# A change to a kernel

A Trainium2 kernel in raw Bass. Each change is traced through the code before it is run; then its result is given, and at the end why.

## The inputs

From the reference program:

~~~python
D_MODEL = 1024
BATCH = 1
SEQ = 256
DEPTH = 1
CONV_DIM = 512
CONV_WIDTH = 31
GLA_HEADS = 4
GLA_DK = 128
GLA_DV = 256
GLA_LOWRANK = 16
GLA_TAU = 16.0
GLA_CHUNK = 64
QK_DIM = GLA_HEADS * GLA_DK
V_DIM = GLA_HEADS * GLA_DV
N_BRANCH = 2
N_GROUPS = 4
EXPERTS_PER_GROUP = 8
N_EXPERTS = N_GROUPS * EXPERTS_PER_GROUP
TOP_K = 2
D_EXPERT = 512
EPS = 1e-6
N_MOD = 6
IN_SIZES = (2 * CONV_DIM, QK_DIM, QK_DIM, V_DIM, V_DIM, GLA_LOWRANK, N_BRANCH * D_MODEL)
IN_DIM = 2 * CONV_DIM + 2 * QK_DIM + 2 * V_DIM + GLA_LOWRANK + N_BRANCH * D_MODEL
ATTN_GROUPS = ((128, 1), (512, 4), (2048, 16))
N_ATTN_GROUPS = len(ATTN_GROUPS)
HEADS_PER_GROUP = 6
ATTN_HEADS = N_ATTN_GROUPS * HEADS_PER_GROUP
HEAD_DIM = 64
ATTN_WIDTH = ATTN_HEADS * HEAD_DIM
ATTN_OUT_WIDTH = HEADS_PER_GROUP * HEAD_DIM
REL_BUCKETS = 32
REL_MAX_DISTANCE = 2048
POOL_WINDOWS = (2, 4, 8, 16)
POOL_WIDTH = D_MODEL
POOL_GROUP = POOL_WIDTH // len(POOL_WINDOWS)
SSD_INNER = D_MODEL
SSD_HEAD_DIM = 64
def setup_inputs(seed=0):
    out = dict(first_inputs(seed))
    for name, value in second_inputs(seed + 1).items():
        if name != "x":
            out[name + "_2"] = value
    return out
def setup_inputs(seed=0):
    import zlib
    import numpy as np
    out = dict(_drawn_inputs(seed))
    spreads = {}
    factors = {'g_norm1': 3.339,
     'b_dw': 8.0,
     'g_conv_ln': 6.402,
     'b_conv_ln': 8.0,
     'b_conv_pw': 8.0,
     'b_a2': 8.0,
     'g_gla_norm': 6.684,
     'g_norm2': 2.878,
     'b_router_g': 8.0,
     'b_router_e': 8.0,
     'rel_bias_2': 7.733,
     'ln1_g_2': 3.582,
     'b_gate_2': 8.0,
     'ssd_conv_b_2': 4.74,
     'ssd_norm_w_2': 6.52,
     'ln2_g_2': 4.694,
     'ffn_conv_b_2': 4.837,
     'final_g_2': 25.873,
     'ssd_d_2': 49.206}
    for name, (base, spread) in spreads.items():
        noise = np.random.default_rng([zlib.crc32(name.encode()), seed]).standard_normal(out[name].shape)
        drawn = base * np.exp(spread * noise) if base else spread * noise
        out[name] = __import__('jax').numpy.asarray(drawn.astype(out[name].dtype))
    for name, factor in factors.items():
        out[name] = (out[name] * factor).astype(out[name].dtype)
    return out
~~~

## The kernel

This version passes the check below. Parts that the changes do not touch are left out, as marked.

~~~python
from contextlib import ExitStack
import concourse.bass as bass
from concourse import mybir
import numpy as np
F32 = mybir.dt.float32
F32R = mybir.dt.float32r
U32 = mybir.dt.uint32
ALU = mybir.AluOpType
ACT = mybir.ActivationFunctionType
AX = mybir.AxisListType.X
P = 128
S = 256
# ... lines 13 to 15 left out
NS = 3
SLOT = 2048
NU = 4
UNIT = 1024
WIDE = 4096
# ... lines 21 to 30 left out
CONSTS = [("ident", 128), ("ones", 128), ("sel", 6), ("u128", 128), ("before", 128), ("invcnt", 4 * 256), ("iota", 64), ("down4", 4)]
CONSTS1 = [("u64", 128), ("masks", 7 * 128), ("oh", 3 * 384)]
CAP = 32
def spans(table):
    at, out = 0, {}
# ... lines 36 to 45 left out
def constants():
    c = np.zeros((P, NCONST), np.float32)
    def put(name, v):
        at, n = CONST_AT[name]
        c[:v.shape[0], at:at + n] = v
    i = np.arange(P)
    put("ident", np.eye(P))
    put("ones", np.ones((P, P)))
    le = i[:, None] <= i[None, :]
    same = i[:, None] // 64 == i[None, :] // 64
    put("u64", (le & same) / 16.0)
    put("u128", le * 1.0)
# ... lines 58 to 62 left out
    put("masks", np.concatenate(ms, 1) * 1.0)
    t = np.arange(S) + 1
    put("invcnt", np.broadcast_to(np.concatenate([1.0 / np.minimum(t, w) for w in WINDOWS]), (P, 4 * S)))
    dist = 255 - np.arange(384)
    nf = np.maximum(dist, 1).astype(np.float32)
    large = 16 + (np.log(nf / np.float32(16)) / np.float32(np.log(2048 / 16)) * np.float32(16)).astype(np.int32)
    bucket = np.where(dist < 16, np.maximum(dist, 0), np.minimum(large, 31))
    oh = np.zeros((33, 3, 384))
    for g, (w, dil) in enumerate(((128, 1), (512, 4), (2048, 16))):
        ok = (dist >= 0) & (dist <= w) & (dist % dil == 0)
        oh[bucket[ok], g, np.arange(384)[ok]] = 1.0
        oh[32, g, ~ok] = -1e30
# ... lines 75 to 81 stand in the diff
    def __init__(self, name):
        self.name, self.sem, self.at, self.count = name, None, {}, 0
    def up(self, label=None, by=1):
        self.count += by
        self.at[label] = self.count
        return self.sem, by
    def __getitem__(self, label):
        return self.sem, self.at.get(label, 1)
    def now(self):
        return self.sem, self.count
class Blank:
    def skip(self, *a, **k):
# ... lines 94 to 105 left out
def build(nc, T, out, scratch):
    ctx = ExitStack()
    with ctx:
# ... lines 109 to 112 left out
        ARENA = 40870
        FINE = 12288
        arena = ctx.enter_context(nc.sbuf_tensor("arena", [P, ARENA], F32))
        with nc.sbuf_tensor("fine1", [P, FINE], F32R) as fine1:
            pass
        with nc.sbuf_tensor("above", [P, FINE], F32) as above:
            pass
        fine2 = ctx.enter_context(nc.sbuf_tensor("fine2", [P, FINE], F32R))
        idxb = ctx.enter_context(nc.sbuf_tensor("idxb", [P, 17], U32))
# ... lines 122 to 125 left out
        def flat(v):
            names = "abcd"[:len(v.shape) - 1]
            return v.rearrange(f"p {' '.join(names)} -> p ({' '.join(names)})")
        top = [0]
        def buf(n, *shape, at=None):
            if at is None:
                at = top[0]
                top[0] += n
            assert at + n <= ARENA, (at, n)
            v = arena[:, at:at + n]
            return shaped(v, *shape) if shape else v
# ... lines 137 to 140 left out
        ring = [buf(SLOT) for _ in range(NS)]
        xbase = top[0]
# ... lines 143 to 155 left out
        aacc_at = top[0]
        aacc = buf(1024, 2, 512)
        base = top[0]
        sq = shaped(flat(xT), 8, 256)
        consts1_at = top[0]
# ... lines 161 to 163 left out
        q_at = top[0]
# ... lines 165 to 170 left out
        early_at = ARENA - 3 * WIDE
        assert top[0] <= early_at
        St = buf(3072, 3, 4, 256, at=early_at)
        qb = buf(1024, 4, 256, at=early_at + 3072)
        top[0] = early_at + WIDE
# ... lines 176 to 180 left out
        attn = buf(1024, 2, 4, 128, at=xbase)
        kdT = buf(1024, 2, 4, 128, at=xbase + 1024)
        a1 = tmpm[:, 0:256]
        oh = shaped(flat(u)[:, 0:1152], 3, 384)
        rep = shaped(scr[:, 0:1152], 3, 384)
        lgT = shaped(scr[:, 2048:3072], 2, 512)
        lx = shaped(scr[:, 3072:4096], 2, 512)
        *es, eb, qe, ke = (scr[:, 1024 * i:1024 * i + 1024] for i in range(5))
        qf, kf, bf = flat(q), flat(kk), flat(bcs)
        dec = small[:, 0:16]
        dec3 = shaped(dec, 4, 4)
        ss = small[:, 16:24]
        rs = small[:, 24:32]
        on = shaped(scr[:, 1024:3072], 2, 1024)
        junk = tmpm[:, 256:512]
        mu = tmpm[:, 0:256]
# ... lines 197 to 203 stand in the diff
            return consts[:, at:at + n] if at < NCONST0 else consts1[:, at - NCONST0:at - NCONST0 + n]
        ident, ones, u128, before = (const(n) for n in ("ident", "ones", "u128", "before"))
        invcnt = shaped(const("invcnt"), 4, 256)
        iota = const("iota")
        down4 = const("down4")
        sel = const("sel")
        eps = col("eps")
        u64 = const("u64")
        masks = shaped(const("masks"), 7, 128).bitcast(U32)
        rtab, wa2 = col("rtab", 0, 18), col("w_a2", 0, 512)
        wr = shaped(col("w_r", 0, 288), 8, 36)
        wa1 = shaped(col("w_a1", 0, 128), 8, 16)
        wdt = shaped(col("w_dt", 0, 128), 8, 16)
        top[0] = base
        lgc = buf(256)
        rt = shaped(buf(256), 2, P)
        gm, wg, mx, oh4, t4, ex, sel8, m8, oi, o1, o2, om, ws, tmp = (rt[:, :, a:a + n] for a, n in (
            (0, 1), (1, 1), (2, 1), (4, 4), (8, 4), (12, 4), (16, 8), (24, 8), (32, 2), (40, 8), (48, 8), (56, 8), (64, 8), (72, 32)))
        comb = buf(64, 2, 32)
        mask = buf(64, 2, 32)
        rank = buf(64, 2, 32)
# ... lines 225 to 246 stand in the diff
        merged = u
        dtx = buf(32)
        dtt = buf(192)
        dx, dl, da, dcs, dd = (dtt[:, 32 * i:32 * i + 32] for i in range(5))
        an = dtt[:, 160:176]
        gate_b = [buf(2048, 8, 256) for _ in range(2)]
        zs = buf(2048, 8, 256)
        p0 = buf(8 * 264, 8, 264)
        base2 = top[0]
        q2 = buf(2304, 9, 256)
        k2 = buf(2304, 9, 256)
# ... lines 258 to 266 left out
        top[0] = base2
        over = top[0]
        top[0] = over + 768
        p1, p2 = (buf(8 * 264, 8, 264) for _ in range(2))
        pd = buf(2048, 8, 256)
        py = shaped(flat(p0)[:, 0:2048], 8, 256)
        xb = buf(12 * 259, 12, 259)
        xc = buf(3072, 12, 256)
        top[0] = over
# ... lines 276 to 279 left out
        ys = shaped(flat(xb)[:, 0:2048], 8, 256)
# ... lines 281 to 283 left out
        assert top[0] <= over + 768 + 2 * 2112 + 2048
        top[0] = base2
# ... lines 286 to 292 left out
        pieces, at_piece, loads, load_at = [], {}, [], {}
        def add_load(name, src, kt, n):
            slot = len(loads) % NS
            load_at[name] = len(loads)
# ... lines 297 to 313 left out
        add_pieces("w_out", T["w_out"][0], 0, 1024)
        LOADS1, PIECES1 = len(loads), len(pieces)
# ... lines 316 to 334 left out
        w_down = [add_load(("down", i), down[256 * i:256 * i + 256, :].rearrange("(t p) n -> p t n", p=P), 2, 1024)
                  for i in range(11)]
        fines = (fine1, fine2)
        x_hi = [shaped(f[:, 0:2048], 8, 256) for f in fines]
        x_lo = [shaped(f[:, 2048:4096], 8, 256) for f in fines]
        w_parts = [[[f[:, 4096 + UNIT * (2 * i + j):4096 + UNIT * (2 * i + j) + UNIT] for j in range(2)] for i in range(NU)]
                   for f in fines]
        FACTOR = dict(q="u1", k="u1", gt="u1", a="u1", r="u1", v="u1", gates="u1", gla_o="og", w_out="merged1",
                      q2="u2", k2="u2", v2="u2", pool="u2", z="u2", gate0="u2", xbc="u2", gate1="u2", gate2="u2",
                      w_b="py", w_c="ys", w_o="merged2", up="u3")
        FIRST = dict(u1="q", og="gla_o", merged1="w_out", u2="q2", py="w_b", ys="w_c", merged2="w_o", u3="up")
        BEFORE = dict(og=("gates", 7), merged1=("gla_o", 3), py=("gate2", 3), ys=("w_b", 3), merged2=("w_c", 3), u3=("w_o", 3))
# ... lines 347 to 358 stand in the diff
            n = 12 * quad + i
            return n % NW, wides[n % NW].rearrange("p (e t n) -> p e t n", e=2, t=4 if i < 8 else 2), n
        def general_of(e0, i):
            n = 96 + 3 * e0 + i
            kt, cs = ((8, 512), (8, 512), (4, 1024))[i]
            at = GENERAL[n % NG]
            return at, shaped(wides[at], kt, cs), n
        x_in, consts_in, cols_in, consts1_in, oh_in = (signal(n) for n in ("x_in", "consts_in", "cols_in", "consts1_in", "oh_in"))
        consts_late, cols_late = signal("consts_late"), signal("cols_late")
        row_out, rep_out, toep_in, final_in = (signal(n) for n in ("bias_row_out", "bias_rows_out", "toep_in", "final_row_in"))
        out_written = [signal(f"out_written{i}") for i in range(4)]
        ada_in = [signal(f"ada_in{i}") for i in range(9)]
        ring_in = [signal(f"ring_in{i}") for i in range(NS)]
        wide_in = [signal(f"wide_in{i}") for i in range(NW)]
        general_in = [signal(f"general_in{i}") for i in range(NW)]
        h_in, ada_row_v, normed, scaled_v, x_lo_v, w_lo_v, out_v = (signal(n) for n in (
            "h_in", "ada_rows_by_vector", "normed", "scaled_by_vector", "x_lo", "w_lo_by_vector", "pieces_out_by_vector"))
        mod_out, logit, cum, decay_v, masked, states_out, conv, lnorm_v, o_norm, og_out = (signal(n) for n in (
            "mod_out", "decay_logits", "cumulated", "decay_by_vector", "masked", "states_out", "conv_taps",
            "layer_norm_by_vector", "o_normed", "o_gated"))
        route, gathered, hid_v, expert_v, general_v, moe_h = (signal(n) for n in (
# ... lines 380 to 387 left out
        rep_on, softplus, decay_a, kd_out, lnorm_a, o_sq, o_norm_a, act_on = (signal(n) for n in (
# ... lines 389 to 396 left out
        x_turned, norm_sum, ada_sum, ada_mod, rep_made, products_of, small_made, scores, kd_turned, states, ln_sum, o_made, on_turned, conv_out = (
            signal(n) for n in ("x_turned", "norm_sum", "ada_sum", "ada_mod", "bias_rows_made", "products", "decay_in", "scores", "kd_turned",
# ... lines 399 to 410 left out
        def lo_done(n, half):
            return w_lo_v[n, half]
        def out_of(name):
            return out_v if name in ON_VECTOR else out_a
        def ada_slot(f):
# ... lines 416 to 421 left out
            return (f - 24) % 3, ada_slots2[(f - 24) % 3], f - 3 if f >= 27 else None
# ... lines 423 to 438 left out
        def tensor_program(e):
# ... lines 440 to 460 left out
            def make_first(p, half, bank):
                name, ph = FACTOR[p.name], int(p.n >= PIECES1)
# ... lines 463 to 472 left out
                if half:
                    for kt in range(KT):
                        e.wait_ge(*x_lo_v[name, "tile", kt])
# ... lines 476 to 478 left out
            def make(half_at):
                p, half = pieces[half_at // 2], half_at % 2
                ph = int(p.n >= PIECES1)
# ... lines 482 to 493 left out
                if first:
                    e.wait_ge(*x_lo_v[FACTOR[p.name], half])
# ... lines 496 to 508 left out
            def advance(name, n):
                for _ in range(n):
                    assert pieces[state["split"] // 2].name == name, (pieces[state["split"] // 2].name, name)
# ... lines 512 to 543 left out
            def norm(i, squares=sq):
# ... lines 545 to 551 left out
                ins.then_inc(*norm_sum.up(i))
# ... lines 553 to 616 left out
            for li in range(7):
# ... lines 618 to 635 left out
                if li == 4:
                    ada_sums(10)
                    bank = misc(route, "bias")
# ... lines 639 to 685 left out
            e.wait_ge(*conv["taps"])
# ... lines 687 to 705 left out
            e.wait_ge(*act_on["conv"])
            for m0 in range(0, 8, 2):
                bank = misc(out_v, ("pw", m0))
                if m0 % 4 == 0:
                    e.wait_ge(*ring_in[load_at["pw", m0 // 4] % NS]["pw", m0 // 4])
# ... lines 711 to 716 left out
            bank = misc(route, "bias row")
            e.wait_ge(*route["bias"])
# ... lines 719 to 727 left out
            advance("w_out", 2)
            ada_sums(15)
            advance("w_out", 2)
            flush()
            bank = misc(rstd_a, 1)
            raw = misc(route, "columns")
            def raw_logits(pair):
                e.wait_ge(*out_v["w_out", pair])
# ... lines 736 to 745 left out
            e.wait_ge(*route["wr"])
# ... lines 747 to 751 left out
            sum_squares(6, False).then_inc(*norm_sum.up(1))
# ... lines 753 to 763 left out
            bank = take(1, route, "count")
            spin(4, bank)
            e.wait_ge(*route["mask"])
            e.wait_ge(*consts_late[0])
            e.matmul(bank[:, 0:64], before, flat(mask), start=True, stop=False, skip_group_check=True)
            e.matmul(bank[:, 32:64], ones, mask[:, 0, :], start=False, stop=True, skip_group_check=True).then_inc(*router.up("ranks"))
            def gather_tokens(quad, gs=(0, 1)):
                for g in gs:
                    bank = take(2 + g, gathered, (quad, g))
                    for j in range(4):
                        k = 4 * g + j
                        for tc in range(2):
                            ins = e.matmul(bank[:, j * P:j * P + P], uT[:, tc, k * P:k * P + P],
# ... lines 777 to 779 left out
            e.wait_ge(*route["hot", 0])
# ... lines 781 to 783 left out
            for quad in range(8):
                i = quad % 2
                if quad == 4:
                    e.wait_ge(*route["flag"])
                    reg = e.alloc_register()
                    e.reg_load(reg, idxb[0:1, 16:17])
# ... lines 790 to 809 left out
                if quad == 0:
                    ada_to_mod(2, bank=4)
                    e.wait_ge(*route["hot"])
# ... lines 813 to 823 left out
                ob = [take(2 + n, (expert_a, expert_v)[n], ("ye", quad)) for n in range(2)]
                e.wait_ge(*hidT_out[quad])
                if quad == 7:
                    for k in range(4):
                        s, _, n = wide_of(quad, 8 + k)
                        slot = shaped(wides[s], 4, 1024)
# ... lines 830 to 850 left out
                for m in range(8):
                    if quad == 0 and m % 2 == 0:
                        take(4 + m // 2, moe_h, m + 1)
                    if m == 0:
                        e.wait_ge(*expert_a["ye", quad])
                    if m == 4:
                        e.wait_ge(*expert_v["ye", quad])
                    if quad == m == 0:
                        e.wait_ge(*mod_out[2])
                    ins = e.matmul(banks[4 + m // 2][:, (m % 2) * 256:(m % 2) * 256 + 256], ye[:, i, m * P:m * P + P],
                                   sendT[:, i, :], start=quad == 0 and m % 2 == 0, stop=quad == 7, skip_group_check=True)
                    if quad == 7 and m % 2 and m < 7:
                        ins.then_inc(*sent.up(("end", m)))
                ins.then_inc(*sent.up(quad))
            with e.If_ne(reg, 0):
# ... lines 866 to 871 stand in the diff
                ins.then_inc(*general_t.up("combT"))
                e.wait_ge(*general_v["combT"])
                for e0 in range(0, NE, 2):
                    bank = banks[1 + e0 // 2 % 3]
                    if e0 >= 6:
                        e.wait_ge(*general_v["combB", e0 - 6])
                    for j in range(2):
                        ins = e.matmul(bank[:, j * 256:j * 256 + 256], ident[0:32, e0 + j:e0 + j + 1].to_broadcast([32, P]),
                                       combT[0:32, :], start=True, stop=True)
                    ins.then_inc(*general_t.up(("combB", e0)))
                e.wait_ge(*general_v["combB", NE - 2])
                e.wait_ge(*general_v["u"])
                for x in range(NE):
# ... lines 885 to 889 left out
                    for g in range(2):
                        for wn in range(2):
                            bank = banks[2 * g + wn]
                            if x:
                                e.wait_ge(*(general_a["silu", x - 1, g] if wn == 0 else general_v["mul", x - 1, g]))
# ... lines 895 to 902 left out
                    e.wait_ge(*general_v["hid", x, 1])
# ... lines 904 to 909 left out
                e.wait_ge(*general_v["hid", NE - 1, 1])
# ... lines 911 to 922 left out
            e.wait_ge(*ring_in[load_at["v8"] % NS]["v8"])
# ... lines 924 to 1008 left out
            for m0 in range(0, 8, 2):
                bank = misc(out_v, ("w_a", m0))
                if m0 % 4 == 0:
                    e.wait_ge(*ring_in[load_at["w_a", m0 // 4] % NS]["w_a", m0 // 4])
# ... lines 1013 to 1018 left out
            e.wait_ge(*ring_in[load_at["pool_w"] % NS]["pool_w"])
# ... lines 1020 to 1151 left out
        def vector_program(e):
# ... lines 1153 to 1155 left out
            def ts(o, a, s_1, f1, s_2=None, f2=None):
                if f2 is None:
                    return e.tensor_scalar(o, a, s_1, None, f1)
                return e.tensor_scalar(o, a, s_1, s_2, f1, f2)
# ... lines 1160 to 1178 left out
            def move_out(p):
# ... lines 1180 to 1186 left out
                elif p.name == "gla_o":
# ... lines 1188 to 1194 left out
                elif p.name == "w_out":
# ... lines 1196 to 1200 left out
                elif p.name == "k2":
# ... lines 1202 to 1204 left out
                elif p.name == "w_b":
# ... lines 1206 to 1208 left out
                elif p.name == "w_c":
# ... lines 1210 to 1212 left out
                elif p.name == "w_o":
# ... lines 1214 to 1216 left out
                elif p.name == "up":
# ... lines 1218 to 1221 left out
                    for j, m in enumerate(ms):
                        ins = ts(cv[i][:, j, :], pads[i][:, j, 0:256], col("ffn_conv_w_2", 3 * m), ALU.mult, col("ffn_conv_b_2", m),
# ... lines 1224 to 1240 left out
            def low_half():
                at = state["split"]
                p, half = pieces[at // 2], at % 2
                hi, lo = (x[:, 0:4 * p.width] for x in w_parts[int(p.n >= PIECES1)][at % NU])
                e.wait_ge(*w_hi_a[p.n, half])
                tt(lo, flat(p.slot[:, 4 * half:4 * half + 4, :]), hi.bitcast(F32), ALU.subtract).then_inc(*w_lo_v.up((p.n, half)))
                state["split"] += 1
                flush(NU - 1)
            def advance(name, n):
                for _ in range(2 * n):
                    assert pieces[state["split"] // 2].name == name, (pieces[state["split"] // 2].name, name)
# ... lines 1252 to 1256 left out
            def x_low(name, src, g):
                at = slice(4 * g, 4 * g + 4)
                ph = int(at_piece[FIRST[name], 0] >= PIECES1)
                e.wait_ge(*x_hi_a[name, g])
                tt(x_lo[ph][:, at, :], src[:, at, :], x_hi[ph][:, at, :].bitcast(F32), ALU.subtract).then_inc(*x_lo_v.up((name, g)))
# ... lines 1262 to 1281 left out
            def norm_split(i, name, g_col):
                ph = int(at_piece[FIRST[name], 0] >= PIECES1)
                for k in range(KT):
# ... lines 1285 to 1287 left out
                    ins.then_inc(*x_lo_v.up((name, "tile", k)))
# ... lines 1289 to 1298 left out
            def scale(k):
                if k % 4 == 0:
                    e.wait_ge(*normed[0, k // 4])
                ts(u[:, k, :], sq[:, k, :], am[:, k:k + 1], ALU.mult, mod[:, k:k + 1], ALU.add).then_inc(*scaled_v.up((0, k)))
            def rest(k):
                e.wait_ge(*scaled_v[0, k])
                e.wait_ge(*x_hi_a["u1", "tile", k])
                tt(x_lo[0][:, k, :], u[:, k, :], x_hi[0][:, k, :].bitcast(F32), ALU.subtract).then_inc(*x_lo_v.up(("u1", "tile", k)))
# ... lines 1307 to 1357 left out
            def factors(li):
# ... lines 1359 to 1361 left out
                late, early = (slice(m, 2 * m), slice(0, m)) if li else (slice(0, 2 * m), slice(0, 2 * m))
# ... lines 1363 to 1368 left out
                tt(ko[:, :, early], kt[:, :, early], et[:, :, early], ALU.mult).then_inc(*decay_v.up(("k", li)))
            def conv_taps():
                e.wait_ge(*out_v["a", 1])
                e.wait_ge(*fills["zp"])
                for m in range(4):
                    ts(cacc[:, m, :], zp[:, m, 0:256], col("w_dw", m * 31), ALU.mult, col("b_dw", m), ALU.add).then_inc(
                        *conv.up((m, 0)))
                yield
                for j in range(1, 31):
                    for m in range(4):
                        e.wait_ge(*conv[m, j - 1])
                        stt(cacc[:, m, :], zp[:, m, j:j + 256], col("w_dw", m * 31 + j), cacc[:, m, :], ALU.mult, ALU.add).then_inc(
                            *conv.up((m, j) if j < 30 or m < 3 else "taps"))
# ... lines 1382 to 1385 left out
            for li in range(7):
# ... lines 1387 to 1407 left out
                if li == STATES_AT:
# ... lines 1409 to 1412 left out
                    tt(flat(qb), qf, eb, ALU.mult).then_inc(*decay_v.up("qb"))
# ... lines 1414 to 1432 left out
                if li == 4:
                    e.wait_ge(*router["bias"])
                    rb = col("router_b")[0:36, :]
                    tt(rb, bank_of(route, "bias")[0:36, 0:1], rb, ALU.add).then_inc(*route.up("bias"))
                    tt(wr, wr, spread(am[:, 8:16], 36), ALU.mult).then_inc(*route.up("wr"))
# ... lines 1438 to 1440 left out
            ts(mu, bank_of(lnorm_v, "mu")[:, 0:256], 1.0 / 512, ALU.mult).then_inc(*lnorm_v.up("mu"))
# ... lines 1442 to 1447 left out
            for tc in range(2):
                for j in range(2):
                    ins = ts(on[:, tc, j * 256:j * 256 + 256], bank_of(o_norm, (tc, 0))[:, j * 256:j * 256 + 256],
# ... lines 1451 to 1456 left out
            for tc in range(2):
                for g in range(2):
                    e.wait_ge(*on_turned[tc, g])
                    e.wait_ge(*act_on["r", g])
# ... lines 1461 to 1465 left out
            e.wait_ge(*act_on["gates", 1])
            for m0 in range(0, 8, 2):
# ... lines 1468 to 1475 left out
                elif m0 < 6:
                    x_low("og", r, m0 // 2 - 1)
            e.wait_ge(*act_on["gates", 3])
            e.wait_ge(*out_v["pw", 6])
            e.wait_ge(*router["bias row"])
            e.tensor_copy(bias_row, bank_of(route, "bias row")[:, 0:36]).then_inc(*route.up("bias row"))
            advance("gla_o", 3)
            advance("w_out", 1)
# ... lines 1484 to 1486 left out
            advance("w_out", 3)
            flush()
            e.wait_ge(*out_v["w_out", 3])
# ... lines 1490 to 1492 left out
            def step(ins, label=None):
                ins.then_inc(*route.up(label))
                e.wait_ge(*route.now())
# ... lines 1496 to 1506 left out
            e.wait_ge(*route["bias row"])
            raw = bank_of(route, "columns")
            logits = shaped(lgc[:, 0:72], 2, 36)
            stt(logits[:, 0, :], raw[:, 0:36], rstd_of[:, 0:1], bias_row, ALU.mult, ALU.add).then_inc(*route.up())
            step(stt(logits[:, 1, :], raw[:, 36:72], rstd_of[:, 1:2], bias_row, ALU.mult, ALU.add), "columns")
            l4, le = logits[:, :, 0:4], logits[:, :, 4:36]
            step(e.reduce_max(gm[:, :, 0], l4, AX))
            tt(ex, l4, over(gm, 4), ALU.subtract).then_inc(*route.up("ex"))
            step(tt(oh4, l4, over(gm, 4), ALU.is_equal))
            step(tt(t4, oh4, repeat(down4, 2), ALU.mult))
            step(e.reduce_max(mx[:, :, 0], t4, AX))
            step(tt(oh4, t4, over(mx, 4), ALU.is_equal))
            step(tt(groups(tmp), groups(le), over(oh4, 4, 8), ALU.mult), "logits")
            step(e.reduce_sum(sel8, tmp.rearrange("p t (g e) -> p t e g", g=4), AX))
            e.max(m8[:, 0, :], sel8[:, 0, :]).then_inc(*route.up())
            step(e.max(m8[:, 1, :], sel8[:, 1, :]))
            for tc in range(2):
                ins = e.max_index(idxb[:, 8 * tc:8 * tc + 8], m8[:, tc, :], sel8[:, tc, :]).then_inc(*route.up("best"))
            tt(ws[:, :, 0:1], m8[:, :, 1:2], m8[:, :, 0:1], ALU.subtract).then_inc(*route.up("gap"))
            e.wait_ge(*route["best"])
            step(e.tensor_copy(oi, shaped(idxb[:, 0:16], 2, 8)[:, :, 0:2]))
            tt(o1, repeat(iota[:, 0:8], 2), over(oi[:, :, 0:1], 8), ALU.is_equal).then_inc(*route.up())
            step(tt(o2, repeat(iota[:, 0:8], 2), over(oi[:, :, 1:2], 8), ALU.is_equal))
            step(tt(om, o1, o2, ALU.add))
            tt(groups(mask), over(oh4, 4, 8), under(om, 4), ALU.mult).then_inc(*route.up("mask"))
            e.wait_ge(*router["ranks"])
            e.wait_ge(*route["mask"])
            ranks = bank_of(route, "count")
            step(stt(slotn, shaped(ranks[:, 0:64], 2, 32), 1.0, mask, ALU.add, ALU.mult))
            def hot_of(e0, n):
                at = iota[:, 1:CAP + 1].rearrange("p (o x c) -> p o x c", o=1, x=1).to_broadcast([P, 2, n, CAP])
                return tt(hot[:, :, e0:e0 + n, :], over(slotn[:, :, e0:e0 + n], n, CAP), at, ALU.is_equal)
            hot_of(0, 4).then_inc(*route.up(("hot", 0)))
            def gather_tokens(quad):
                i = quad % 2
                for g in range(2):
# ... lines 1543 to 1545 left out
                    for j in range(4):
                        k = 4 * g + j
                        ts(xg[:, i, k, :], bank_of(gathered, (quad, g))[:, j * P:j * P + P], perm[:, 0, k:k + 1], ALU.mult,
# ... lines 1549 to 1551 left out
            hot_of(4, 28).then_inc(*route.up("hot"))
            e.wait_ge(*route_a["ex"])
            e.reciprocal(wg, wg).then_inc(*route.up())
            e.wait_ge(*route_a["gap"])
            step(ts(ws[:, :, 2:3], ws[:, :, 1:2], 1.0, ALU.add))
            step(e.reciprocal(ws[:, :, 3:4], ws[:, :, 2:3]))
            step(tt(ws[:, :, 4:5], ws[:, :, 3:4], wg, ALU.mult))
            tt(o1, o1, over(ws[:, :, 4:5], 8), ALU.mult).then_inc(*route.up())
            step(tt(ws[:, :, 5:6], ws[:, :, 4:5], ws[:, :, 1:2], ALU.mult))
            step(tt(o2, o2, over(ws[:, :, 5:6], 8), ALU.mult))
            step(tt(o1, o1, o2, ALU.add))
            step(tt(groups(comb), over(oh4, 4, 8), under(o1, 4), ALU.mult), "comb")
# ... lines 1564 to 1571 stand in the diff
                if quad == 4:
                    e.wait_ge(*route["flag"])
                    reg = e.alloc_register()
                    e.reg_load(reg, idxb[0:1, 16:17])
                e.wait_ge(*silu_a[quad])
                e.wait_ge(*up_made[quad, 7])
                if quad:
                    e.wait_ge(*hid_turned[quad - 1])
                tt(hid.rearrange("p (t a) -> p a t", t=4), shaped(s1, P, 4), shaped(banks[1][:, :], P, 4), ALU.mult).then_inc(
                    *hid_v.up(quad))
                if quad == 0:
                    mod_of(2)
# ... lines 1584 to 1588 left out
                tt(sendw[:, i, :, :].rearrange("p t (e c) -> p t e c", e=4), hot[:, :, 4 * quad:4 * quad + 4, :],
                   comb[:, :, 4 * quad:4 * quad + 4].rearrange("p t (e o) -> p t e o", o=1).to_broadcast([P, 2, 4, CAP]),
# ... lines 1591 to 1594 left out
                e.tensor_copy(ye[:, i, 512:1024], banks[3][:, :]).then_inc(*expert_v.up(("ye", quad)))
            with e.If_ne(reg, 0):
                e.wait_ge(*sent[7])
                e.wait_ge(*general_t["row"])
                for g in range(2):
                    tt(u[:, 4 * g:4 * g + 4, :], repeat(banks[0][:, 256:512], 4), h[:, 4 * g:4 * g + 4, :], ALU.mult).then_inc(
                        *general_v.up(("u", g)))
                for k in range(KT):
                    e.wait_ge(*general_v["u", k // 4])
                    ts(u[:, k, :], u[:, k, :], am[:, 8 + k:9 + k], ALU.mult, mod[:, 24 + k:25 + k], ALU.add).then_inc(*general_v.up("u"))
                e.wait_ge(*general_t["combT"])
                e.tensor_copy(combT[0:32, :], banks[0][0:32, 0:256]).then_inc(*general_v.up("combT"))
                for e0 in range(0, NE, 2):
                    e.wait_ge(*general_t["combB", e0])
                    e.tensor_copy(combB[:, e0:e0 + 2, :], shaped(banks[1 + e0 // 2 % 3][:, :], 2, 256)).then_inc(
                        *general_v.up(("combB", e0)))
                e.wait_ge(*general_v["combB", NE - 2])
                for x in range(NE):
                    hb = x % 2
                    for g in range(2):
# ... lines 1615 to 1619 left out
                        tt(hv, shaped(sG[:, g, :], 2, 256), shaped(banks[2 * g + 1][:, :], 2, 256), ALU.mult).then_inc(
                            *general_v.up(("mul", x, g)))
                        e.wait_ge(*general_v["mul", x, g])
                        tt(hv, hv, combB[:, x:x + 1, :].to_broadcast([P, 2, 256]), ALU.mult).then_inc(*general_v.up(("hid", x, g)))
                e.wait_ge(*general_t["down", NE - 1])
                e.wait_ge(*general_v["hid", NE - 1, 1])
# ... lines 1626 to 1632 left out
            for k in range(KT):
                if k % 4 == 0:
                    e.wait_ge(*normed[2, k // 4])
                ts(h[:, k, :], sq[:, k, :], am[:, 16 + k:17 + k], ALU.mult, mod[:, 48 + k:49 + k], ALU.add).then_inc(*scaled_v.up((2, k)))
# ... lines 1637 to 1641 left out
            for k in range(KT):
                ts(u[:, k, :], sq[:, k, :], col("ln1_g_2", k), ALU.mult).then_inc(*scaled_v.up((3, k)))
# ... lines 1644 to 1649 left out
            def soften(n):
# ... lines 1651 to 1666 left out
                ts(mx, mx, -1.0, ALU.mult).then_inc(*soft_v.up(("max", n)))
# ... lines 1668 to 1747 left out
            for b in range(3):
                for m in range(4 * b, 4 * b + 4):
                    ts(xc[:, m, :], xb[:, m, 0:256], col("ssd_conv_w_2", 4 * m), ALU.mult, col("ssd_conv_b_2", m), ALU.add).then_inc(
# ... lines 1751 to 1770 left out
            def decayed(n):
# ... lines 1772 to 1785 left out
                for j in range(4):
                    ins = ts(Lb[:, j * P:j * P + P], bank[:, j * P:j * P + P],
# ... lines 1788 to 1822 left out
            e.wait_ge(*act_on["z", 1])
# ... lines 1824 to 1891 left out
        def scalar_program(e):
# ... lines 1893 to 1895 left out
            def move_out(p):
# ... lines 1897 to 1900 left out
                for j, ps in enumerate(one):
# ... lines 1902 to 1904 left out
                    elif p.name == "k":
                        ins = act(kk[:, m, :], ps, ACT.Copy)
                    elif p.name == "gt":
                        ins = act(sig[:, m, :], ps, ACT.Sigmoid)
                    elif p.name == "r":
                        ins = act(r[:, m, :], ps, ACT.Copy)
                    elif p.name == "gates":
                        ins = act(gates[:, m, :], ps, ACT.Copy)
                    elif p.name == "q2":
                        ins = act(q2[:, m, :], ps, ACT.Copy, scale=0.125)
                    elif p.name == "pool":
                        ins = act(p0[:, m, 8:264], ps, ACT.Copy)
                    elif p.name == "z":
                        ins = act(zs[:, m, :], ps, ACT.Copy)
                    elif p.name in ("gate0", "gate1", "gate2"):
                        i = int(p.name[4])
                        ins = act(gate_b[i % 2][:, m, :], ps, ACT.Identity, bias=col("b_gate_2", 8 * i + m))
                    elif p.name == "xbc":
# ... lines 1923 to 1925 left out
                elif p.name == "v2":
                    ins = act(vT[:, :, c:c + 256], both, ACT.Copy)
                elif p.name == "up":
# ... lines 1929 to 1942 left out
            def high_half():
                at = state["split"]
                p, half = pieces[at // 2], at % 2
                if half == 0:
                    e.wait_ge(*ring_in[load_at[p.name, p.i] % NS][p.name, p.i])
                if NU <= at < 2 * PIECES1 or at >= 2 * PIECES1 + NU:
                    e.wait_ge(*products_of[(at - NU) // 2, at % 2])
                elif at >= 2 * PIECES1:
                    e.wait_ge(*sent[7])
                hi = w_parts[int(p.n >= PIECES1)][at % NU][0][:, 0:4 * p.width]
                act(hi, flat(p.slot[:, 4 * half:4 * half + 4, :]), ACT.Copy).then_inc(*w_hi_a.up((p.n, half)))
                state["split"] += 1
                flush(NU - 1)
            def advance(name, n):
                for _ in range(2 * n):
                    assert pieces[state["split"] // 2].name == name, (pieces[state["split"] // 2].name, name)
# ... lines 1959 to 1963 left out
            def x_high(name, src, g):
# ... lines 1965 to 1968 left out
                act(x_hi[int(at_piece[FIRST[name], 0] >= PIECES1)][:, at, :], src[:, at, :], ACT.Copy).then_inc(*x_hi_a.up((name, g)))
# ... lines 1970 to 1974 left out
            def root(i):
                e.wait_ge(*norm_sum[i])
                act(rstd_of, bank_of(rstd_a, i)[:, 0:2], ACT.Sqrt, bias=eps, scale=1.0 / D).then_inc(*rstd_a.up(i))
            def norm_split(i, name, scale_col, shift_col=None):
                hi = x_hi[int(at_piece[FIRST[name], 0] >= PIECES1)]
# ... lines 1980 to 2080 left out
            ins.then_inc(*act_on.up("conv"))
            e.wait_ge(*out_a["r", 3])
            for g in range(2):
                act(r[:, 4 * g:4 * g + 4, :], r[:, 4 * g:4 * g + 4, :], ACT.Silu).then_inc(*act_on.up(("r", g)))
            flush()
            e.wait_ge(*out_a["gates", 7])
            for g in range(4):
                act(gates[:, 4 * g:4 * g + 4, :], gates[:, 4 * g:4 * g + 4, :], ACT.Sigmoid).then_inc(*act_on.up(("gates", g)))
            advance("gla_o", 1)
            for g in range(2):
                e.wait_ge(*og_out[1, g])
                x_high("og", r, g)
# ... lines 2093 to 2095 left out
            advance("w_out", 1)
# ... lines 2097 to 2099 left out
            advance("w_out", 1)
            advance("w_out", 2)
            flush()
            rows_ada(2)
            norm_rows(1, lambda pair: out_v["w_out", pair])
            e.wait_ge(*normed[1, "r"])
            for tc in range(2):
                for g in range(2):
                    e.wait_ge(*u_turned[tc, g])
                    act(shaped(uT[:, tc, :], 8, P)[:, :, 64 * g:64 * g + 64],
                        bank_of(uT_out, (tc, g))[:, :].rearrange("p (a t) -> p t a", t=8), ACT.Copy,
                        scale=rstd_of[:, tc:tc + 1]).then_inc(*uT_out.up((tc, g)))
            e.wait_ge(*route["ex"])
# ... lines 2113 to 2115 left out
            e.wait_ge(*route["gap"])
            act(ws[:, :, 1:2], ws[:, :, 0:1], ACT.Exp).then_inc(*route_a.up("gap"))
            for quad in range(8):
                i = quad % 2
                if quad == 4:
                    e.wait_ge(*route["flag"])
                    reg = e.alloc_register()
                    e.reg_load(reg, idxb[0:1, 16:17])
# ... lines 2124 to 2134 left out
                act(ye[:, i, 0:512], banks[2][:, :], ACT.Copy).then_inc(*expert_a.up(("ye", quad)))
            with e.If_ne(reg, 0):
                e.wait_ge(*sent[7])
                for x in range(NE):
                    for g in range(2):
                        e.wait_ge(*general_t["up", x, g, 0])
                        if x:
                            e.wait_ge(*general_v["mul", x - 1, g])
                        act(sG[:, g, :], banks[2 * g][:, :], ACT.Silu).then_inc(*general_a.up(("silu", x, g)))
                e.wait_ge(*general_t["down", NE - 1])
                e.wait_ge(*general_v["hid", NE - 1, 1])
# ... lines 2146 to 2207 left out
            for g in range(2):
                act(zs[:, 4 * g:4 * g + 4, :], zs[:, 4 * g:4 * g + 4, :], ACT.Silu).then_inc(*act_on.up(("z", g)))
# ... lines 2210 to 2273 left out
            def down_high(n):
                if n % 2 == 0:
                    e.wait_ge(*ring_in[load_at["down", n // 2] % NS]["down", n // 2])
# ... lines 2277 to 2307 left out
        def gpsimd_program(e):
            e.memset(cz[:, :, :], 0.0).then_inc(*fills.up("cz"))
            e.memset(a1[0:17, :], 1.0).then_inc(*fills.up("a1"))
            e.memset(zp[:, :, 0:30], 0.0).then_inc(*fills.up("zp"))
            e.wait_ge(*row_out[0])
            e.wait_ge(*scores[2, 1])
            e.dma_start(bass.AP(scratch.tensor, 0, [[rows, P], [1, rows]]),
                        bass.AP(scratch.tensor, P * rows, [[0, P], [1, rows]])).then_inc(*rep_out.up(0, 16))
            e.wait_ge(*moe_h[7])
            e.memset(p0[:, :, 0:8], 0.0).then_inc(*fills.up("p0"))
            e.wait_ge(*yaF_out[1])
            e.memset(p1[:, :, 0:8], 0.0)
            e.memset(p2[:, :, 0:8], 0.0).then_inc(*fills.up("p12"))
            e.memset(xb[:, :, 0:3], 0.0).then_inc(*fills.up("xb"))
            e.wait_ge(*out_v["w_c", 3])
# ... lines 2323 to 2335 stand in the diff
            def load(name, n=1):
                for i in range(n):
                    label = (name, first[name]) if name in first else name
                    at = load_at[label]
                    prior = at - NS
                    if prior >= 0 and not LOADS1 <= at < LOADS1 + NS:
                        kind = names[prior]
                        if kind in at_piece:
                            e.wait_ge(*lo_done(at_piece[kind], 1))
                        elif kind[0] == "down":
                            e.wait_ge(*down_v["w", 2 * kind[1] + 1])
                        else:
                            e.wait_ge(*fp32_done(kind))
                    elif prior >= 0:
                        e.wait_ge(*sent[7])
                    slot, src = loads[at]
                    e.dma_start(slot, src).then_inc(*ring_in[at % NS].up(label, 16))
                    if name in first:
                        first[name] += 1
            names = list(load_at)
# ... lines 2356 to 2359 left out
                if kind == "pool_w":
                    return branch_out["pool", 3]
                if kind[0] == "pw":
                    return conv_out[4 * kind[1] + 2]
                return branch_out["w_a", 4 * kind[1] + 2]
            def expert(quad, i):
                s, slot, n = wide_of(quad, i)
                if n >= NW:
                    prior, pi = (n - NW) // 12, (n - NW) % 12
                    e.wait_ge(*(up_made[prior, pi | 1] if pi < 8 else down_made[prior, pi - 8 | 1]))
                elif n < len(early):
                    e.wait_ge(*on_turned[1, 1])
# ... lines 2372 to 2382 stand in the diff
                    return
                src, at, kt = (w1v, 4 * (i // 2), 4) if i < 4 else (w3v, 4 * (i // 2) - 8, 4) if i < 8 else (w2v, 2 * (i // 2) - 8, 2)
                for x in range(2):
                    e.dma_start(slot[:, x, :, :], src[quad, :, 2 * (i % 2) + x, at:at + kt, :]).then_inc(*wide_in[s].up(n, 16))
            e.dma_start(xT, T["x"].rearrange("o (t p) d -> p (o t) d", p=P)).then_inc(*x_in.up(0, 16))
            e.dma_start(consts[:, 0:CONSTS_FIRST], T["consts"][:, 0:CONSTS_FIRST]).then_inc(*consts_in.up("first", 16))
            e.dma_start(cols[:, 0:COLS_FIRST], T["cols"][:, 0:COLS_FIRST]).then_inc(*cols_in.up("first", 16))
            for j in range(4):
                ada(j)
                if j == 1:
                    e.dma_start(flat(oh)[0:33, :], T["consts"][0:33, NCONST0 + NCONST1:NCONST]).then_inc(*oh_in.up(0, 16))
            load("q", 2)
# ... lines 2395 to 2398 left out
            ada(4)
            e.dma_start(consts[:, CONSTS_FIRST:NCONST0], T["consts"][:, CONSTS_FIRST:NCONST0]).then_inc(*consts_late.up(0, 16))
            load("gt", 1)
            ada(5)
            load("gt", 1)
            ada(6)
            load("a", 2)
            ada(7)
            load("r", 3)
            ada(8)
            load("r", 1)
            load("v", 2)
            ada(9)
            load("v", 2)
            load("gates", 2)
            ada(10)
# ... lines 2415 to 2422 stand in the diff
            expert(0, 1)
            ada(13)
            load("gla_o", 2)
            ada(14)
            load("w_out", 3)
# ... lines 2428 to 2433 stand in the diff
                    reg = e.alloc_register()
                    e.reg_load(reg, idxb[0:1, 16:17])
                for i in range(0 if quad else len(early), 12):
                    expert(quad, i)
            with e.If_ne(reg, 0):
                e.wait_ge(*sent[7])
                for x in range(NE):
                    for i, name in enumerate(("w1", "w3", "w2")):
                        s, slot, n = general_of(x, i)
                        if n - 96 >= NG:
                            px, pi = (n - NG - 96) // 3, (n - NG - 96) % 3
                            e.wait_ge(*(general_t["up", px, 1, pi] if pi < 2 else general_t["down", px]))
                        e.dma_start(slot, T[name][0, x].rearrange("(t p) n -> p t n", p=P)).then_inc(*general_in[s].up(n, 16))
                for s in GENERAL:
# ... lines 2448 to 2490 left out
DIRECT = ["x", "w_ada", "w_in", "w_conv_pw", "w_gla_o", "w_out", "w1", "w3", "w2", "w_ada_f", "w_in_2", "w_a_2", "pool_w_2", "w_b_2", "w_c_2", "w_o_2",
          "ffn_w_up_2", "ffn_w_down_2"]
def lay_columns(inputs):
# ... lines 2494 to 2497 left out
    def pad(v):
        return np.concatenate([v, np.zeros((P - v.shape[0], v.shape[1]), np.float32)])
    def tiles(v):
        return v.reshape(-1, P, v.shape[1]).transpose(1, 0, 2).reshape(P, -1)
    def rows(v):
        return np.broadcast_to(v.reshape(1, -1), (P, v.size))
    a = {k: np.asarray(v) for k, v in inputs.items()}
    parts = {
        "w_dw": taps(a["w_dw"][0]), "ssd_conv_w_2": taps(a["ssd_conv_w_2"][0]),
        "ffn_conv_w_2": taps(a["ffn_conv_w_2"][0]),
        "ssd_d_2": fcol(np.repeat(a["ssd_d_2"][0], 64)),
        "router_b": pad(np.concatenate([a["b_router_g"][0], a["b_router_e"][0]]).reshape(-1, 1)),
        "dt_bias": rows(a["ssd_dt_bias_2"][0]), "a_log": rows(a["ssd_a_log_2"][0]),
        "eps": np.full((P, 1), 1e-6, np.float32),
        "rtab": pad(np.concatenate([a["rel_bias_2"], np.ones((1, 18), np.float32)])),
        "w_a2": pad(np.concatenate([a["w_a2"][0], a["b_a2"]])),
        "w_a1": tiles(a["w_in"][0][:, IN1["a1"]:IN1["a1"] + 16]),
        "w_dt": tiles(a["w_in_2"][0][:, IN2["dt"]:IN2["dt"] + 16]),
        "w_r": tiles(np.concatenate([a["w_router_g"][0], a["w_router_e"][0]], 1)),
    }
    out = []
    for name, n in COLS:
        v = parts[name] if name in parts else fcol(a[name])
        assert v.shape == (P, n), (name, v.shape)
        out.append(v)
    return np.ascontiguousarray(np.concatenate(out, 1).astype(np.float32, copy=False))
def kernel(**inputs):
# ... lines 2525 to 2527 left out
    arrays = {n: np.ascontiguousarray(np.asarray(inputs[n])) for n in DIRECT}
    arrays["cols"] = lay_columns(inputs)
    arrays["consts"] = constants()
    arrays["final_row"] = np.ascontiguousarray(np.broadcast_to(np.asarray(inputs["final_g_2"]).reshape(1, D), (P, D)))
# ... lines 2532 to 2540 left out
~~~

## The check

Each version is built for the chip and then run in the instruction-level simulator with its race detector on. The run must end, and the outputs must be finite and agree with the reference within bounds. A version can fail by a data race, a semaphore race, a deadlock, NaN or inf, wrong values, a read of memory that it has not written, or a refusal by the build. The simulator fills memory that was never written with NaN and refuses most reads of bytes that still belong to an earlier tile. The race detector takes semaphore waits and drains, with what follows from them, as order. Queue order serves between TensorE's matmuls and transposes, except in the row-tile case below; on another engine it does not order a compute instruction's write after an earlier compute instruction's read, whatever the distance. It also counts as data races, when nothing orders them, two engines on one PSUM bank and 32-partition quadrant, reads included; two matmuls from different row tiles of one tiling mode into one bank and quadrant; and two Pool instructions in which different Q7 cores both read or both write the same 16 partitions, the cores being counted from each operand's start partition. A wait on an engine's compute instruction covers its earlier compute instructions. Most reads of SBUF or PSUM bytes last written under another tensor's name are refused, padding included.

## Change 1, to the kernel above

~~~diff
--- before.py
+++ after.py
@@ -75,7 +75,7 @@
     put("oh", oh.reshape(33, -1))
     put("before", (i[:, None] < i[None, :]) * 1.0)
     put("sel", (i[:, None] % 32 == np.arange(6)[None, :]) * 1.0)
-    put("iota", np.broadcast_to(np.arange(64), (P, 64)))
+    put("iota", np.broadcast_to(np.where(np.arange(64) < 9, np.arange(64), -7), (P, 64)))
     put("down4", np.broadcast_to(4 - np.arange(4), (P, 4)))
     return c
 class Signal:
@@ -197,7 +197,7 @@
         ada_slots = [flat(gates)[:, 0:SLOT], flat(gates)[:, SLOT:2 * SLOT], flat(St)[:, 0:SLOT], arena[:, q_at:q_at + SLOT],
                      flat(v), scr[:, 0:SLOT], scr[:, SLOT:2 * SLOT], arena[:, q_at - SLOT:q_at],
                      arena[:, early_at + SLOT:early_at + 2 * SLOT]]
-        ada_slots2 = [arena[:, q_at:q_at + SLOT], flat(v), arena[:, consts1_at:consts1_at + SLOT]]
+        ada_slots2 = [arena[:, xbase:xbase + SLOT], arena[:, consts1_at:consts1_at + SLOT], flat(u)]
         assert NCONST1 + 1024 >= SLOT
         def const(name):
             at, n = CONST_AT[name]
@@ -225,22 +225,24 @@
         slotn = buf(64, 2, 32)
         combO = buf(64, 2, 32)
         cnt = buf(2)
-        uT_at = top[0]
-        uT = buf(2048, 2, 1024)
+        uT_at = 0
+        uT = buf(2048, 2, 1024, at=uT_at)
         hot = buf(2 * 32 * CAP, 2, 32, CAP)
         hot2 = hot.rearrange("p t e c -> p t (e c)")
+        assert top[0] <= q_at
+        top[0] = q_at + WIDE
         sendw = buf(512, 2, 2, 128)
         sendT = buf(512, 2, 256)
         xg = buf(2048, 2, 8, 128)
         s1 = buf(512)
         hid = buf(512)
         hidT = buf(1024, 2, 4, 128, at=aacc_at)
-        ye = buf(2048, 2, 1024)
+        ye = buf(2048, 2, 1024, at=xbase)
         moe_end = top[0]
         assert moe_end <= early_at
         combT = buf(256, at=xbase + 1024)
-        combB = buf(8192, 32, 256, at=uT_at + 2048)
-        assert uT_at + 2048 + 8192 <= moe_end
+        combB = buf(8192, 32, 256, at=q_at)
+        assert q_at + 8192 <= moe_end
         hidG = buf(2048, 2, 4, 256, at=uT_at)
         sG = buf(1024, 2, 512, at=xbase)
         top[0] = base
@@ -347,12 +349,10 @@
         ROWS = ("v", "v2")
         TILE_BY_TILE = ("u1", "u2", "u3")
         ON_VECTOR = ("a", "gla_o", "w_out", "k2", "w_b", "w_c", "w_o")
-        early = [arena[:, at:at + WIDE] for at in (early_at + WIDE, early_at + 2 * WIDE, early_at)]
-        wides = early + [arena[:, 0:WIDE]] + [above[:, WIDE * i:WIDE * i + WIDE] for i in range(FINE // WIDE)] + [
-            arena[:, WIDE:2 * WIDE]]
-        assert 2 * WIDE == xbase + 2048
+        early = [arena[:, at:at + WIDE] for at in (early_at + WIDE, early_at + 2 * WIDE, early_at, q_at)]
+        wides = early + [arena[:, SLOT:SLOT + WIDE]] + [above[:, WIDE * i:WIDE * i + WIDE] for i in range(FINE // WIDE)]
         NW = len(wides)
-        GENERAL = list(range(NW - 1))
+        GENERAL = [i for i in range(NW) if i != 3]
         NG = len(GENERAL)
         w1v, w3v, w2v = (T[n][0].rearrange("(j e) (p t) n -> j p e t n", e=4, p=P) for n in ("w1", "w3", "w2"))
         def wide_of(quad, i):
@@ -866,6 +866,7 @@
                 for tc in range(2):
                     ins = as_row(banks[0][:, 256 + tc * P:256 + tc * P + P], tc)
                 ins.then_inc(*general_t.up("row"))
+                e.wait_ge(*general_v["u", 1])
                 e.wait_ge(*route["combO"])
                 for tc in range(2):
                     ins = e.transpose(banks[0][0:32, tc * P:tc * P + P], combO[:, tc, :], ident)
@@ -1564,8 +1565,8 @@
             step(e.tensor_copy(rank, shaped(ranks[:, 0:64], 2, 32)))
             e.wait_ge(*router["count"])
             step(e.reduce_max(cnt[:, 0:1], ranks[:, 64:96], AX), "count")
-            ts(idxb[:, 16:17], cnt[:, 0:1], CAP + 0.5, ALU.is_gt).then_inc(*route.up("flag"))
-            step(ts(combO, rank, CAP - 0.5, ALU.is_gt))
+            ts(idxb[:, 16:17], cnt[:, 0:1], 8.5, ALU.is_gt).then_inc(*route.up("flag"))
+            step(ts(combO, rank, 7.5, ALU.is_gt))
             step(tt(combO, combO, comb, ALU.mult), "combO")
             for quad in range(8):
                 i = quad % 2
@@ -2323,13 +2324,15 @@
             for i in range(NP_):
                 e.memset(pads[i][:, :, 0:2], 0.0).then_inc(*fills.up(("ffn", i)))
         def sync_program(e):
-            def ada(j):
-                for f in (2 * j, 2 * j + 1):
+            def ada(j, halves=(0, 1)):
+                for f in (2 * j + i for i in halves):
                     s, mem, prior = ada_slot(f)
                     if prior is not None:
                         e.wait_ge(*ada_sum[prior])
+                    elif f == 25:
+                        e.wait_ge(*act_on["conv"])
                     elif f == 26:
-                        e.wait_ge(*act_on["conv"])
+                        e.wait_ge(*x_lo_v["og", 1])
                     elif f >= 24:
                         e.wait_ge(*o_made[1, 1])
                     e.dma_start(shaped(mem, 4, 512), ada_source(f)).then_inc(*ada_in[s].up(f, 16))
@@ -2372,11 +2375,10 @@
                     if n == 1:
                         e.wait_ge(*lnorm_v["scaled"])
                 elif n == len(early):
-                    e.wait_ge(*w_lo_v[PIECES1 - 1, 1])
-                elif n < NW - 1:
+                    assert load_at["w_out", 3] % NS == 0
+                    e.wait_ge(*w_lo_v[PIECES1 - 2, 1])
+                else:
                     e.wait_ge(*products_of[PIECES1 - 1, 1])
-                else:
-                    e.wait_ge(*norm_sum[1])
                 if quad == 7 and i >= 8:
                     for x in range(4):
                         e.dma_start(shaped(wides[s], 4, 1024)[:, x, :], w2v[quad, :, x, i - 8, :]).then_inc(*wide_in[s].up(n, 16))
@@ -2415,8 +2417,9 @@
             load("gates", 2)
             ada(11)
             load("gates", 4)
-            ada(12)
+            ada(12, (0,))
             load("pw", 2)
+            ada(12, (1,))
             load("gla_o", 1)
             expert(0, 0)
             load("gla_o", 1)
@@ -2428,6 +2431,7 @@
             ada(15)
             load("w_out", 1)
             expert(0, 2)
+            expert(0, 3)
             for quad in range(8):
                 if quad == 4:
                     e.wait_ge(*route["flag"])
~~~

### Trace

1. The diff, hunk by hunk.
 - `constants`: "iota" keeps 0..8 and becomes -7 from entry 9.
 - `ada_slots2`: the three slots become `xbase`, `consts1_at` and `flat(u)`.
 - MoE layout: `uT` moves to arena 0, `top` jumps to `q_at + WIDE` after `hot`, `ye` to `xbase`, `combB` to `q_at`. `hidG` follows `uT_at` to 0.
 - `early`/`wides`/`GENERAL`: `q_at` becomes the fourth early slot, the ring slot becomes `arena[2048:6144]`, and index 3 leaves `GENERAL`.
 - Tensor general branch: one added wait, `general_v["u", 1]`.
 - Router: the flag threshold becomes 8.5, the `combO` threshold 7.5.
 - `ada`: takes halves; f=25 waits `act_on["conv"]`, f=26 waits `x_lo_v["og", 1]`.
 - `expert`: new waits at n=4 and above.
 - Sync order: `ada(12)` is split around `load("pw", 2)`, and `expert(0, 3)` is issued early.

2. Does the new iota spoil the routing? `hot_of` reads `iota[:, 1:CAP + 1]`, now 1..8 and then -7 twenty-four times. `slotn` is (rank+1)*mask, so it is 0 or at least 1. Ranks 0..7 match slots 0..7; nothing matches -7 and 0 matches nothing. `o1` and `o2` read `iota[:, 0:8]`, unchanged as 0..7. Tokens of rank 8 and above get no slot, and `combO` takes `rank > 7.5`, the same tokens. No token is lost or counted twice. The flag is set for a count of 9 or more: 9 > 8.5, 8 is not. With 256 tokens, two choices and 32 experts the mean count is 16, so the general branch runs. The arithmetic is exact in its split; this exercises the overflow branch and is not a stub.

3. Constants of the layout. The removed `assert 2 * WIDE == xbase + 2048` gives `xbase` = 6144, so the ring is 0..6144 in three slots of 2048. `hot` ends at base + 256 + 256 + 320 + 2 + 2048 = base + 2882, which must not pass `q_at`; the length up to `q_at` lies in left-out lines. From `q_at + 4096` come 512 + 512 + 2048 + 512 + 512 = 4096, so `moe_end` is `q_at + 8192`, exactly what `combB` needs. `NW` is 4 + 1 + 3 = 8 as before, and `NG` is 7 as before.

4. Is `uT` at ring slot 0 written over a weight in use? `assert load_at["w_out", 3] % NS == 0` puts the last phase-1 load in slot 0. Scalar writes `uT` after `u_turned`, in a stretch that starts with `norm_rows(1, lambda pair: out_v["w_out", pair])`. That output needs the products, which need `w_lo_v` of the last piece, the last vector read of slot 0. Scalar's own read precedes that through `w_hi_a`. Closed.

5. The wide slot at arena 2048..6144 covers ring slots 1 and 2, holding `w_out` 1 and 2. It is index 4, which is `n == len(early)`, and waits `w_lo_v[PIECES1 - 2, 1]`, the second half of `w_out` 2. Vector waits on that piece's high half before it reads, so both readers of slots 1 and 2 are done. Indices 5..7 are `above` and wait `products_of[PIECES1 - 1, 1]`. The dropped `norm_sum[1]` wait belonged to the slot that covered `xbase`, which no wide slot touches now.

6. `expert(0, 3)` into `q_at`. Its own wait is `on_turned[1, 1]`, but sync issues it after `load("w_out", 1)` for `w_out` 3, whose prior is `w_out` 0: `lo_done(at_piece[kind], 1)`. Vector reaches that half after the whole pw loop, so q, k, v and attention work is past. Which buffers fill the 4096 words from `q_at` is in left-out lines.

7. `ye` at `xbase` shares bytes with `sq`. Its first write follows the down products of quad 0, issued by TensorE after `sum_squares(6, False)`. The old readers of `sq` are done. In the general branch `sG` and `combT` lie over `ye`; scalar waits `sent[7]`, and vector waits `sent[7]` before writing `combT`. Closed.

8. The ada slots. f=24, 27 and 30 use `xbase`; f=24 waits `o_made[1, 1]`, after `attn` has been read. Could scalar's `norm_rows(1)` overwrite `sq` while f=30 is read? Scalar runs `rows_ada(2)` first, and f 24..31 are that last ada matrix, so its rows follow those sums; its body is left out. f=25 takes `consts1_at` with the `act_on["conv"]` wait that this slot had under f=26. f=26 takes `u` after `x_lo_v["og", 1]`; the users of `u` at that stage are mostly in left-out lines.

9. Does this create a cycle? f=25 comes after `load("pw", 2)` and before the first `gla_o`. Scalar signals `act_on["conv"]` before `advance("gla_o", 1)`, so it needs no `gla_o`. f=26 needs `x_lo_v["og", 1]`, reached at m0 = 4 of the vector pw loop; that takes pw 0 and 1 and the scalar high half, after one `gla_o` piece. Two `gla_o` loads precede f=26. Where TensorE calls `ada_sums(12)` and `ada_sums(13)` is left out; the printed lines hold no cycle.

10. The general branch, bank 0. Vector reads `banks[0][:, 256:512]` for `u`, while TensorE transposes `combO` into `banks[0][0:32, ...]`. The Trainium skill's PSUM page says two engines on one bank and quadrant collide even at different columns. The added `e.wait_ge(*general_v["u", 1])` orders the two. Vector posts it after `general_t["row"]` and before it waits `general_t["combT"]`, so no cycle arises.

11. Banks 0..3 over the experts. x=0 follows `general_v["combB", NE - 2]`; later x wait `silu` for wn = 0 and `mul` for wn = 1. The scalar and vector reads are both covered.

12. General memory. `combB` spans `q_at`..+8192: wide index 3, excluded from `GENERAL`, plus `sendw`..`hid`, idle after `sent[7]`. `hidG` at 0..2048 meets no general slot, since the ring slot starts at 2048. Phase-2 loads reuse ring slot 0 after sync's branch. The last general load, n = 191, uses `GENERAL[2]` for `down` of expert 31. The body of `for s in GENERAL:` is left out; no printed line lets a load overtake it.

13. Weighing. The split of ranks is exact, the moved slots have matching waits, and the PSUM hazard of the branch that now runs is closed. The riskiest new access is the general branch's bank 0, closed by `e.wait_ge(*general_v["u", 1])`. The remaining doubt is a race over `u` or `hidG` in left-out lines. The forecast is a pass.

Verdict before the run: it passes the check (chance of passing: 68 in 100).

### Result

The version passed the check.

## Why change 1 passed

A near version failed with a data race:

~~~text
PsumBankConflict: PSUM bank conflict (core 0): DVE READ(bank0) and the earlier PE WRITE(bank0) both use PSUM bank 0, partitions 0-31, and nothing orders them: the earlier instruction is PE instruction #2986 and engine DVE is only synchronized with PE instructions through #2984.
Prior Instruction I-8608 :  PE Matmult out=[dt.float32@bank0_set+128:[[512, 32], [1, 128]]] in=[dt.float32@arena_set+8192:[[40870, 128], [1, 128]], dt.float32@arena_set+17528:[[40870, 128], [1, 32]]] start_tensor_calc=True stop_tensor_calc=True is_transpose=True tile_size=(128, 32) tile_position=(0, 0)  update:S[general_products]++1
[cut]
~~~

From that version to this one:

~~~diff
--- before.py
+++ after.py
@@ -867,4 +867,5 @@
                     ins = as_row(banks[0][:, 256 + tc * P:256 + tc * P + P], tc)
                 ins.then_inc(*general_t.up("row"))
+                e.wait_ge(*general_v["u", 1])
                 e.wait_ge(*route["combO"])
                 for tc in range(2):
~~~

The place most easily broken is PSUM bank 0 in the overflow branch. Vector builds `u` from `repeat(banks[0][:, 256:512], 4)`, while TensorE goes on to transpose `combO` into `banks[0][0:32, tc * P:tc * P + P]`. The columns differ, but bank and quadrant (partitions 0-31) are shared. The check's rules and the PSUM page of the Trainium skill both count that as a conflict between two engines.

`e.wait_ge(*general_v["u", 1])` holds the transposes until both reads are done; a wait on g = 1 covers the earlier g = 0. `route["combO"]` cannot do this, because Vector posts it before it enters the branch.

The near version differs only by that wait. Its PE instruction writes `bank0_set+128` with `is_transpose=True`, which fits the tc = 1 transpose that posts `combT`. The DVE read is synchronized only through #2984, and #2986 is the transpose. The printed part of the message does not show the DVE instruction, but the two `u` reads are Vector's only reads of bank 0 between its waits on `general_t["row"]` and `general_t["combT"]`.

The original kernel also lacks the wait. Its flag needed a count above `CAP + 0.5`, 32.5, so its checked run most likely skipped the branch. The threshold of 8.5 makes the branch run, as the near version's message confirms. A chip run: not run.

The trace in hindsight. The forecast was right. Step 10 decided it: it named the shared bank, the two accesses and the added wait, and the near version's message shows the conflict. The recounts agree: `base + 2882`, `moe_end` at `q_at + 8192`, `NW` 8, `NG` 7, n = 191 on `GENERAL[2]`, f=26 after two `gla_o` loads.

One phrase of step 1 is wrong, without effect on the verdict: "new waits at n=4 and above" does not hold for n = 5 and 6, which wait on `products_of[PIECES1 - 1, 1]` as before, while n = 3 also changes, to `on_turned[1, 1]`. 

Step 6 (the buffers at `q_at`), step 7 (`sq` at `xbase`), step 8 (users of `u`), step 9 (the place of the `ada_sums` calls) and step 12 (the body after `for s in GENERAL:`) rested partly on left-out lines. For this run the pass settles the races and the deadlock they left open, and step 2's claim that the overflow branch gives right values.

To carry over. When a changed threshold makes a seldom-taken branch run, check every PSUM bank in it for one engine still reading a bank and quadrant that TensorE writes next, even at other columns.
